# A change to a kernel

A Trainium2 kernel in raw Bass. Each change is traced through the code before it is run; then its result is given, and at the end why.

## The inputs

From the reference program:

~~~python
D_MODEL = 1024
BATCH = 1
SEQ = 1024
DEPTH = 2
DEC_BATCH = 8
DEC_SEQ = 8
PAST_LEN = 256
PAGE_SIZE = 128
N_A_LAYERS = DEPTH // 2
N_B_LAYERS = DEPTH - N_A_LAYERS
CONV_W = 3
D_FF = 4 * D_MODEL
N_HEADS = 16
N_KV = 4
HEAD_DIM = D_MODEL // N_HEADS
GROUP = N_HEADS // N_KV
N_BRANCH = 3
L_CMP = 32
L_SEL = 64
N_SEL = 8
WINDOW = 512
Q_BLOCK = 128
EPS = 1e-6
NEG = -1e30
FORCE = 1e4
kernel_name = 'yoco_shortconv_nsa_step'
_drawn_inputs = setup_inputs
def setup_inputs(seed: int = 0) -> dict:
    key = jax.random.key(seed)
    ks = jax.random.split(key, 24)
    n_pages = PAST_LEN // PAGE_SIZE
    n_used = DEC_BATCH * n_pages
    n_pool = n_used + n_used // 4
    w_buf = min(WINDOW, PAST_LEN)
    row = (2, N_KV, HEAD_DIM)
    def w(k, shape, fan_in):
        return jax.random.normal(k, shape, jnp.float32) * fan_in ** -0.5
    def gain(k, shape):
        return 1.0 + 0.02 * jax.random.normal(k, shape, jnp.float32)
    page_table = jax.random.permutation(ks[0], n_pool)[:n_used].reshape(DEC_BATCH, n_pages).astype(jnp.int32)
    return {
        'x_prompt': jax.random.normal(ks[1], (BATCH, SEQ, D_MODEL), jnp.float32),
        'x_sample': jax.random.normal(ks[2], (DEC_BATCH, DEC_SEQ, D_MODEL), jnp.float32),
        'cache_cmp_kv': jax.random.normal(ks[3], (n_pool, PAGE_SIZE) + row, jnp.float32),
        'cache_slc_kv': jax.random.normal(ks[4], (n_pool, PAGE_SIZE) + row, jnp.float32),
        'cache_win_kv': jax.random.normal(ks[5], (DEC_BATCH, w_buf) + row, jnp.float32),
        'state_conv': jax.random.normal(ks[6], (N_A_LAYERS, DEC_BATCH, CONV_W - 1, D_MODEL), jnp.float32),
        'page_table': page_table,
        'norm1': gain(ks[7], (DEPTH, D_MODEL)),
        'a_w_in': w(ks[8], (N_A_LAYERS, D_MODEL, 3 * D_MODEL), D_MODEL),
        'a_conv_w': w(ks[9], (N_A_LAYERS, CONV_W, D_MODEL), CONV_W),
        'a_w_out': w(ks[10], (N_A_LAYERS, D_MODEL, D_MODEL), D_MODEL),
        'kv_norm': gain(ks[11], (D_MODEL,)),
        'w_kv': w(ks[12], (D_MODEL, N_BRANCH * 2 * N_KV * HEAD_DIM), D_MODEL),
        'kc_norm': gain(ks[13], (HEAD_DIM,)),
        'ks_norm': gain(ks[14], (HEAD_DIM,)),
        'kw_norm': gain(ks[15], (HEAD_DIM,)),
        'b_w_qg': w(ks[16], (N_B_LAYERS, D_MODEL, N_HEADS * HEAD_DIM + N_HEADS * N_BRANCH), D_MODEL),
        'b_q_norm': gain(ks[17], (N_B_LAYERS, HEAD_DIM)),
        'b_w_o': w(ks[18], (N_B_LAYERS, N_HEADS * HEAD_DIM, D_MODEL), N_HEADS * HEAD_DIM),
        'norm2': gain(ks[19], (DEPTH, D_MODEL)),
        'w_up': w(ks[20], (DEPTH, D_MODEL, D_FF), D_MODEL),
        'w_down': w(ks[21], (DEPTH, D_FF, D_MODEL), D_FF),
    }
def setup_inputs(seed=0):
    import zlib
    import numpy as np
    out = dict(_drawn_inputs(seed))
    spreads = {}
    factors = {'kv_norm': 2.798,
     'kc_norm': 105.416,
     'ks_norm': 14.281,
     'kw_norm': 42.524,
     'b_q_norm': 8.0,
     'norm2': 2.824,
     'cache_cmp_kv': 5.678}
    for name, (base, spread) in spreads.items():
        noise = np.random.default_rng([zlib.crc32(name.encode()), seed]).standard_normal(out[name].shape)
        drawn = base * np.exp(spread * noise) if base else spread * noise
        out[name] = __import__('jax').numpy.asarray(drawn.astype(out[name].dtype))
    for name, factor in factors.items():
        out[name] = (out[name] * factor).astype(out[name].dtype)
    return out
~~~

## The kernel

This version passes the check below. Parts that the changes do not touch are left out, as marked.

~~~python
from contextlib import ExitStack
import concourse.bass as bass
import concourse.mybir as mybir
import numpy as np
F32 = mybir.dt.float32
F32R = mybir.dt.float32r
BF16 = mybir.dt.bfloat16
I32 = mybir.dt.int32
ALU = mybir.AluOpType
ACT = mybir.ActivationFunctionType
AX = mybir.AxisListType
P = 128
D = 1024
KC = D // P
TP, TS = 1024, 64
PIECE = 364
T = 3 * PIECE
# ... lines 18 to 20 left out
NS = 8
PAST = 256
NH, NKV, HD = 16, 4, 64
# ... lines 24 to 45 left out
        self.eng, self.sem, self.done, self.start, self.it, self.step = eng, sem, 0, 0, None, 0
# ... lines 47 to 53 left out
        self.it, self.step, self.start = it, step, self.done
# ... lines 55 to 58 left out
        self.done, self.it = self.start + (last - first) * self.step, None
def sp_units(sp, st, lo, hi, looped=True):
# ... lines 61 to 83 left out
def pe_tile(pe, st, hi, lo, chunks, cols, m_set, slot, k_wait=None):
    for k in range(chunks):
        if k_wait is not None:
# ... lines 87 to 94 left out
def pe_unit(pe, st, u, m, slot, stage=None):
# ... lines 96 to 98 left out
    k_wait = None if stage is None else (lambda k: pe.wait_ge(st.h_ready, KC * stage + k + 1))
# ... lines 100 to 112 left out
def dve_recip(dve, st, n):
    dve.wait_ge(st.rt_ready, 3 * n + 3)
    dve.reciprocal(st.rs[:, 0:T], st.rs[:, 0:T]).then_inc(st.rs_ready, 1)
# ... lines 116 to 134 left out
def pool_sumsq(pool, st, n, wait):
    base = 15 * n
    for k in range(KC):
        wait(k)
        if k == 0:
            pool.tensor_tensor(st.sqacc[:, 0:T], st.x[:, 0, 0:T], st.x[:, 0, 0:T], ALU.mult).then_inc(st.sq_sum, 1)
            pool.wait_ge(st.sq_sum, base + 1)
            continue
        pool.tensor_tensor(st.sq[:, 0:T], st.x[:, k, 0:T], st.x[:, k, 0:T], ALU.mult).then_inc(st.sq_sum, 1)
        pool.wait_ge(st.sq_sum, base + 2 * k)
        pool.tensor_tensor(st.sqacc[:, 0:T], st.sqacc[:, 0:T], st.sq[:, 0:T], ALU.add).then_inc(st.sq_sum, 1)
# ... lines 146 to 166 left out
def dve_conv(dve, st):
    w = st.convw
    def body(it, first):
        for j in range(6):
# ... lines 171 to 182 left out
            elif j % 3 == 1:
                dve.wait_ge(st.acc_ready, u + 1)
                dve.wait_ge(st.acc_free, u)
                if not first or par:
                    dve.wait_ge(st.pool_u, 4 * c)
                dve.tensor_tensor(three(st.u0), acc, three(st.cgs), ALU.mult).then_inc(st.acc_free, 1)
            else:
                ue = st.uext[:, par, :]
                us = ue[:, TP + 2:TP + 2 + NS * 10].rearrange("p (s t) -> p s t", t=10)
                zs = st.z[:, TP:TP + TS].rearrange("p (s t) -> p s t", t=8)
# ... lines 193 to 198 left out
                for i in (1, 0):
                    dve.wait_ge(st.conv_z, n0 + (2 if i else 4))
                    dve.scalar_tensor_tensor(out=st.z[:, 0:TP], in0=ue[:, i:TP + i], scalar=cw[i],
                                             in1=st.z[:, 0:TP], op0=ALU.mult, op1=ALU.add).then_inc(st.conv_z, 1)
                    dve.scalar_tensor_tensor(out=zs, in0=us[:, :, i:8 + i], scalar=cw[i],
                                             in1=zs, op0=ALU.mult, op1=ALU.add).then_inc(st.conv_z, 1)
# ... lines 205 to 211 left out
def pool_conv(pool, st):
    def body(it, first):
        for par in range(2):
            c = it * 2 + par
            ue = st.uext[:, par, :]
            us = ue[:, TP + 2:TP + 2 + NS * 10].rearrange("p (s t) -> p s t", t=10)
            if first and par == 0:
                pool.wait_ge(st.rs_ready, 1)
            if not first:
# ... lines 221 to 226 left out
            u0s, rss = (v[:, TP:TP + TS].rearrange("p (s t) -> p s t", t=8) for v in (st.u0, st.rs))
# ... lines 228 to 234 left out
            pool.tensor_tensor(yz, yz, st.rs[:, 0:T], ALU.mult).then_inc(st.yz_ready, 1)
# ... lines 236 to 248 left out
def dve_add(dve, st, u0, m0):
    with dve.Fori(0, 4) as it:
        for j in range(2):
            dve_split_w(dve, st, it * 2 + (u0 + j + 1), (j + 1) % 2)
            dve.wait_ge(st.acc_ready, it * 2 + (m0 + j + 1))
            x = three(st.x[:, bass.ds(it * 2 + j, 1), 0:T], True)
            dve.tensor_tensor(x, st.acc[:, 3 * j:3 * j + 3, 0:PIECE], x, ALU.add).then_inc(st.acc_free, 1)
def pe_mlp(pe, st, u0, m0, h0, stage, norm):
# ... lines 257 to 263 stand in the diff
            for half in range(2):
                m = 4 + (j - 4) * 2 + half
                pe.wait_ge(st.acc_free, s * MLP_M + (m0 + m - 1))
# ... lines 267 to 273 left out
def act_mlp(act, st, u0, m0, h0, norm):
    def body(s, first, last):
        for j in range(8):
            if first and j == 0:
# ... lines 278 to 280 left out
            elif not (first and j == 1) and not (last and j == 7):
# ... lines 282 to 293 left out
def dve_mlp(dve, st, u0, m0, h0, norm):
    def body(s, first, last):
        for j in range(8):
            if first and j == 0:
# ... lines 298 to 300 left out
            elif not (first and j == 1) and not (last and j == 7):
# ... lines 302 to 313 left out
            else:
                for half in range(2):
# ... lines 316 to 318 left out
                    x = three(st.x[:, m - 4, 0:T])
                    dve.tensor_tensor(x, st.acc[:, 3 * (m % 2):3 * (m % 2) + 3, 0:PIECE], x, ALU.add).then_inc(
# ... lines 321 to 325 left out
def three(a, whole=False):
    if whole:
        a = a.rearrange("p a t -> p (a t)")
    return a[:, 0:T].rearrange("p (n t) -> p n t", t=PIECE)
TILES = 9
ROWS = [P] * 8 + [TS]
# ... lines 332 to 335 left out
def pe_rows(pe, st):
    pe.wait_ge(st.sq_sum, 15 * 3)
    for i in range(TILES):
# ... lines 339 to 345 stand in the diff
                  stop=(n == 2 * NS - 1)).then_inc(st.cc_used, 1)
    def second(q):
        r, i = divmod(q, TILES)
        kind, rows = rows_kind(r), ROWS[i]
        if kind == "raw" and i < 8:
# ... lines 351 to 353 left out
            if i == 0 and r == 1:
                pe.wait_ge(st.pool_out, 1)
            pe.matmul(st.aux[:, r, 0:GC], st.pool_p[:, 28 - 4 * i:28 - 4 * i + P], st.krow[:, q % 3, :],
                      start=(i == 0), stop=(i == 7)).then_inc(st.pooled, 1)
        elif kind == "k":
            n = tr_index(q)
            pe.wait_ge(st.kn_ready, kn_index(q) + 1)
            if n < 2:
                pe.wait_ge(st.pool_out, 3)
            else:
                pe.wait_ge(st.kt_evac, n - 1)
            for g in range(NKV):
                ins = pe.transpose(st.aux[0:HD, n % 2, g * rows:(g + 1) * rows],
                                   st.kn[0:rows, q % 3, g * HD:(g + 1) * HD], st.ident[0:rows, 0:rows])
            ins.then_inc(st.kt_ready, 1)
    for q in range(N_G * TILES + 2):
        if q < N_G * TILES:
# ... lines 371 to 376 left out
            for k in range(KC):
# ... lines 378 to 382 left out
                    ins = pe.matmul(st.acc[0:rows, q % 6, 0:cols], h[:, k, i * P:i * P + rows], w[:, k, 0:cols],
                                    start=(k == 0 and n_pass == 0), stop=(k == KC - 1 and n_pass == 2))
# ... lines 385 to 390 stand in the diff
    act.wait_ge(st.row_ss, 1)
    act.activation(st.rrow[:, :], st.aux[:, 0, 0:18].rearrange("p (i b) -> p i b", b=2)[:, :, 0], ACT.Sqrt,
# ... lines 393 to 429 left out
    def kt(q):
        r, i = divmod(q, TILES)
        if rows_kind(r) == "k":
            n, rows = tr_index(q), ROWS[i]
            act.wait_ge(st.kt_ready, n + 1)
            act.activation(st.kt[:, r // 2 - 1, :, i * P:i * P + rows],
                           st.aux[0:HD, n % 2, 0:NKV * rows].rearrange("p (g t) -> p g t", g=NKV),
# ... lines 437 to 449 left out
def dve_rows(dve, st):
# ... lines 451 to 460 left out
    def squares(q):
        r, i = divmod(q, TILES)
        if rows_kind(r) in ("k", "q"):
# ... lines 464 to 468 left out
            dve.tensor_reduce(st.kss[0:rows, q % 3, :], st.ksq[0:rows, :].rearrange("p (g d) -> p g d", d=HD),
                              AX.X, ALU.add).then_inc(st.k_ss, 1)
            dve.wait_ge(st.k_ss, n + 1)
    def norm(q):
        r, i = divmod(q, TILES)
        if rows_kind(r) in ("k", "q"):
# ... lines 475 to 494 left out
            dve.tensor_tensor(out.rearrange("p (g d) -> p g d", d=HD), kn0,
                              st.rgain[0:rows, gain, :].unsqueeze(1).to_broadcast([rows, NKV, HD]),
# ... lines 497 to 505 stand in the diff
            for r in range(2):
                dve.wait_ge(st.pooled, 8 * r + 8)
                dve.tensor_copy(st.means[:, 0, r * GC:(r + 1) * GC], st.aux[:, r, 0:GC]).then_inc(st.pool_out, 1)
# ... lines 509 to 515 left out
    for n, rows in ((0, P), (8, TS)):
        g = st.gates[0:rows, n:(8 if n == 0 else 9), :]
        dve.tensor_scalar(g, g, 1.0, None, ALU.add).then_inc(st.gate, 1)
# ... lines 519 to 521 left out
def row_stores(q):
# ... lines 523 to 527 left out
    if r >= 4:
        n = NS if i == 8 else int(i >= 4)
    return n, "kn" if kind == "k" else "v" if kind == "v" and i < 8 else "krow"
def sp_rows(sp, st):
# ... lines 532 to 543 left out
    for n in range(2 * NS):
        if n >= 4:
            sp.wait_ge(st.cc_used, n - 3)
        sp.dma_start(st.cc[:, n % 4, :], page(sp, st, st.cmp_pool, n)).then_inc(st.cc_in[n % 4], 16)
    sp.dma_start(st.x_spill, st.x[:, :, :]).then_inc(st.spilled, 16)
    for r in range(N_G):
        if r + 1 < N_G:
            load(r + 1)
        for i in range(TILES):
# ... lines 553 to 565 left out
            sem = st.v_out if sem is None else sem[q % 3]
# ... lines 567 to 571 left out
            else:
                for s in range(NS):
                    sp.dma_start(st.s_win[s, PAST - 8:PAST, c:c + GC], src[8 * s:8 * s + 8, :]).then_inc(sem, 16)
class Stores:
    def __init__(self, st):
        self.st, self.before = st, {}
        n = {"kn": [0] * 3, "krow": [0] * 3}
        for q in range(N_G * TILES):
            self.before[q] = {w: tuple(v) for w, v in n.items()}
            k, w = row_stores(q)
# ... lines 582 to 588 stand in the diff
    items = [("qt", 0, 0), ("qt", 0, 1), ("cmp", 0), ("pct", 0), ("pcv", 0)]
# ... lines 590 to 609 stand in the diff
    def __init__(self):
        self.items = schedule()
        self.index = {it: n for n, it in enumerate(self.items)}
        self.units = [it for it in self.items if it[0] in ("u", "su")]
        self.unit = {it: n for n, it in enumerate(self.units)}
        self.pieces, self.first, self.upto = [], {}, {}
        for it in self.units:
            self.first[it] = len(self.pieces)
            blocks = [(j, b) for j in range(self.n_heads(it)) for b in range(self.blocks(it))]
            for c in range(0, len(blocks), 4):
                self.pieces.append(blocks[c:c + 4])
            self.upto[it] = len(self.pieces)
        self.groups = []
        for it in self.units:
            g = self.group_key(it)
            if not self.groups or self.groups[-1] != g:
# ... lines 626 to 631 stand in the diff
                self.last_s[it[1]] = n
    @staticmethod
    def n_heads(it):
# ... lines 635 to 639 left out
    def blocks(it):
        if it[0] == "su":
# ... lines 642 to 646 left out
def heads(st, i):
    if i < 8:
        return lambda h: st.qt[:, i % 2, h, :]
    return lambda h: st.q2h[:, h, :]
def taken(st, eng, n):
    eng.wait_ge(st.set_free[n % 2], n // 2 + 1)
def pe_attention(pe, st, plan):
    def scores(n, it):
        kind, i = it[0], it[1]
        if n >= 2:
            taken(st, pe, n - 2)
# ... lines 658 to 661 left out
        rows = ROWS[i] if kind not in ("su",) else P
        if kind == "qt":
# ... lines 664 to 668 left out
        elif kind == "cmp":
            for half in range(1 if i == 8 else 2):
                taken(st, pe, plan.index[("qt", i, half)])
# ... lines 672 to 680 left out
        elif kind == "pct":
# ... lines 682 to 685 left out
        elif kind == "pcv":
            taken(st, pe, plan.index[("pct", i)])
            nj, vc = (4, st.vc_p) if i < 8 else (8, st.vc_s)
            w = D // nj
            for j in range(nj):
# ... lines 691 to 697 stand in the diff
        elif kind == "u":
            br = it[3]
            nb, b0 = plan.blocks(it), plan.first_block(it)
            masked = br == 0 and i >= 4
            if masked and it[2] == 0:
                taken(st, pe, plan.index[("sel", i)])
# ... lines 704 to 732 left out
        ins.then_inc(st.s_ready, 1)
    def transposes(it):
        taken(st, pe, plan.index[it])
        p = st.p[:, plan.unit[it] % 2, :]
        stride = heads_at_once(it[1])[1] if it[0] == "u" else 0
        for pc in range(plan.first[it], plan.upto[it]):
# ... lines 739 to 741 left out
            for k, (j, b) in enumerate(plan.pieces[pc]):
                w = 8 if it[0] == "su" and b == 2 else P
                ins = pe.transpose(bank[0:w, k * P:(k + 1) * P], p[:, j * stride + b * P:j * stride + b * P + w],
                                   st.ident[:, :])
            ins.then_inc(st.pt_ready, 1)
    def products(it):
        group = plan.group[plan.group_key(it)]
        ob = st.aux[:, group % 2, :]
        if group >= 2:
            pe.wait_ge(st.o_free, group - 1)
        for pc in range(plan.first[it], plan.upto[it]):
            pe.wait_ge(st.pt_taken[pc % 2], pc // 2 + 1)
            pt = st.pt[:, plan.unit[it] % 2, (pc - plan.first[it]) * 512:(pc - plan.first[it] + 1) * 512]
            if it[0] == "u":
                br = it[3]
                for k, (j, b) in enumerate(plan.pieces[pc]):
                    h = it[2] + j
                    col = (br * 4 + h % 4) * HD
                    ins = pe.matmul(ob[:, col:col + HD], pt[:, k * P:(k + 1) * P],
                                    st.v[:, br, plan.first_block(it) + b, (h // 4) * HD:(h // 4 + 1) * HD],
                                    start=(b == 0), stop=(b == plan.blocks(it) - 1))
            else:
                s, br = it[1:]
                for g in range(NKV):
                    for j in range(3):
                        w = 8 if j == 2 else P
                        v = (st.vnew[:, s % 2, br, g * HD:(g + 1) * HD] if j == 2
                             else st.vcc[:, s % 2, br, j, g * HD:(g + 1) * HD])
                        ins = pe.matmul(ob[32 * g:32 * g + 32, br * HD:(br + 1) * HD],
                                        pt[0:w, j * P + 32 * g:j * P + 32 * g + 32], v,
                                        start=(j == 0), stop=(j == 2))
            ins.then_inc(st.pv_done, 1)
    before, before2 = None, None
# ... lines 775 to 781 stand in the diff
        if before is not None:
            transposes(before)
        if before2 is not None:
            products(before2)
        before, before2 = (it if it[0] in ("u", "su") else None), before
def take_pieces(eng, copy, st, plan, it, parity):
    un = plan.unit[it]
    for pc in range(plan.first[it], plan.upto[it]):
        if pc % 2 != parity:
            continue
        eng.wait_ge(st.pt_ready, pc + 1)
        if un >= 2:
            eng.wait_ge(st.pv_done, plan.upto[plan.units[un - 2]])
        a, w = (pc - plan.first[it]) * 512, len(plan.pieces[pc]) * P
        if it[0] == "su":
# ... lines 797 to 800 left out
def act_attention(act, st, plan):
    def copy(out, src):
        return act.activation(out, src, ACT.Copy)
    before, exp_due = None, {}
    for n, it in enumerate(plan.items):
        if it == LAST:
# ... lines 807 to 815 left out
        rows = ROWS[i] if kind != "su" else P
        if kind == "cmp":
            exp_due[min(n + 2, plan.index[("pct", i)])] = i
        elif kind != "pcv":
            act.wait_ge(st.s_ready, n + 1)
        if kind == "qt":
            if i >= 2 and it[2] == 0:
                act.wait_ge(st.s_ready, plan.last_s[i - 2] + 1)
            if i == 8:
                copy(st.q2h[:, :, :], s[0:HD, :].rearrange("p (h t) -> p h t", t=TS))
                copy(st.q2[:, :, :].rearrange("p s (h t) -> p s h t", t=8),
                     s[0:HD, :].rearrange("p (h s t) -> p s h t", h=NH, s=NS)).then_inc(free, 1)
            else:
                copy(st.qt[:, i % 2, 8 * it[2]:8 * it[2] + 8, :],
# ... lines 830 to 832 left out
        elif kind == "pct":
            w = (4 if i < 8 else 8) * rows
            copy(st.q[:, i, 0:w], s[:, 0:w]).then_inc(free, 1)
        elif kind == "ot":
            act.activation(st.hhi[:, :, i * P:i * P + rows],
                           s[:, 0:KC * rows].rearrange("p (c t) -> p c t", c=KC), ACT.Copy).then_inc(st.ot_hi, 1)
        elif kind in ("u", "su"):
            un = plan.unit[it]
            if un >= 2:
                act.wait_ge(st.pt_ready, plan.upto[plan.units[un - 2]])
            group = plan.group[plan.group_key(it)]
            if group >= 2:
                act.wait_ge(st.o_free, group - 1)
            act.wait_ge(st.max_ready, un + 1)
            w = PAST + 8 if kind == "su" else plan.blocks(it) * P
            for j in range(plan.n_heads(it)):
                a = j * heads_at_once(i)[1] if kind == "u" else 0
                col = it[2] if kind == "su" else it[3] * 4 + it[2] % 4 + j
                ins = act.activation(st.p[:, un % 2, a:a + w], s[:, a:a + w], ACT.Exp,
                                     bias=st.nmax[:, un % 4, j:j + 1], accum_out=st.sums[:, group % 2, col:col + 1])
            ins.then_inc(free, 1)
        if before is not None:
            take_pieces(act, copy, st, plan, before, 1)
        before = it if kind in ("u", "su") else None
def pool_attention(pool, st, plan):
# ... lines 858 to 881 left out
    def due_add(group, key):
        pool.wait_ge(st.o_free, group + 1)
        if key[0] == "p":
            i, g = key[1:]
            t = st.comb[:, :]
            o = st.oacc[:, i % 2, g * GC:(g + 1) * GC]
            pool.tensor_tensor(st.comb2[:, :], t[:, 0:GC], t[:, GC:2 * GC], ALU.add).then_inc(st.comb_used, 1)
            pool.wait_ge(st.comb_used, group + 1)
# ... lines 890 to 900 stand in the diff
            i, last = it[1], plan.index[("pct", it[1])]
            order += [(n + 0.5, less_max, (i,)), (min(n + 2, last) + (0.5 if n + 2 < last else -0.4), only_valid, (i,)),
                      (min(n + 3, last) + (0.5 if n + 3 < last else -0.3), over_sum, (i,)),
# ... lines 904 to 913 stand in the diff
        for g in range(NKV):
            ins = pe.transpose(st.aux[0:HD, w, g * rows:(g + 1) * rows], st.kn[0:rows, w, g * HD:(g + 1) * HD],
# ... lines 916 to 922 left out
def prep_dve(dve, st):
# ... lines 924 to 928 left out
    for h in range(4):
        chain(dve.tensor_copy(st.vc_p[32 * h:32 * h + 32, :, h * HD:(h + 1) * HD],
                              st.means[32 * h:32 * h + 32, 0, GC:2 * GC].rearrange("p (g d) -> p g d", d=HD)))
    for h in range(2):
        chain(dve.tensor_copy(st.vc_s[64 * h:64 * h + 64, :, h * HD:(h + 1) * HD],
                              st.means[64 * h:64 * h + 64, 1, GC:2 * GC].rearrange("p (g d) -> p g d", d=HD)))
    for w, rows in ((0, 32), (1, 64)):
        m = st.means[0:rows, w, 0:GC]
        chain(dve.tensor_tensor(st.ksq[0:rows, :], m, m, ALU.mult))
        dve.tensor_reduce(st.kss[0:rows, w, :], st.ksq[0:rows, :].rearrange("p (g d) -> p g d", d=HD), AX.X,
                          ALU.add).then_inc(st.prep_ss, 1)
# ... lines 940 to 949 left out
        src = st.aux[0:HD, w, 0:NKV * rows].rearrange("p (g n) -> p g n", g=NKV)
# ... lines 951 to 955 left out
def dve_attention(dve, st, plan):
    def sums(i):
# ... lines 958 to 961 left out
        dve.tensor_reduce(c, pc, AX.X, ALU.add).then_inc(st.c_sum, 1)
# ... lines 963 to 967 left out
    def choose(i):
        n = i - 4
        dve.wait_ge(st.pc_step, 3 * i + 3)
        if n:
            dve.wait_ge(st.s_ready, plan.index[("sel", i - 1)] + 1)
# ... lines 973 to 976 left out
        dve.tensor_reduce(st.pairs[:, :], st.pc[:, 0:512].rearrange("p (m b) -> p m b", b=2), AX.X,
                          ALU.add).then_inc(st.imp_read, 1)
# ... lines 979 to 981 left out
        chain(dve.tensor_reduce(st.imp[:, :, :], st.pairs[:, :].rearrange("p (g h b) -> p g b h", g=4, h=4), AX.X,
                                ALU.add))
        chain(dve.tensor_tensor(st.imp[:, :, :], st.imp[:, :, :],
                                st.keep[:, n, :].unsqueeze(1).to_broadcast([P, 4, 16]), ALU.mult))
        chain(dve.tensor_tensor(st.imp[:, :, :], st.imp[:, :, :],
                                st.force[:, n, :].unsqueeze(1).to_broadcast([P, 4, 16]), ALU.add))
# ... lines 988 to 994 left out
    def combine(group):
        key = plan.groups[group]
        dve.wait_ge(st.pv_done, plan.upto[plan.last_unit[key]])
        if group:
            dve.wait_ge(st.comb_used, group)
        w = 8 if key[0] == "p" else 2
        rec, coef = st.rec[:, 0:w], st.coef[:, 0:w]
        dve.reciprocal(rec, st.sums[:, group % 2, 0:w]).then_inc(st.coef_step, 1)
        dve.wait_ge(st.coef_step, 2 * group + 1)
        if w == 8:
            i, g = key[1:]
            gate = st.gates[:, i, :].rearrange("p (h b) -> p b h", b=3)[:, 1:3, 4 * g:4 * g + 4]
            dve.tensor_tensor(coef.rearrange("p (b h) -> p b h", b=2), rec.rearrange("p (b h) -> p b h", b=2), gate,
                              ALU.mult).then_inc(st.coef_step, 1)
        else:
            if key[1] == 0:
                dve.wait_ge(st.gs_in, 16 * NH)
            dve.tensor_tensor(coef, rec, st.gs[:, key[1], 1:3], ALU.mult).then_inc(st.coef_step, 1)
        dve.wait_ge(st.coef_step, 2 * group + 2)
        dve.tensor_tensor(st.comb[:, 0:w * HD].rearrange("p (u d) -> p u d", d=HD),
                          st.aux[:, group % 2, 0:w * HD].rearrange("p (u d) -> p u d", d=HD),
                          coef.unsqueeze(2).to_broadcast([P, w, HD]), ALU.mult).then_inc(st.o_free, 1)
        dve.wait_ge(st.o_free, group + 1)
    due = {}
    for n, it in enumerate(plan.items):
        if it[0] == "cmp":
            due.setdefault(min(n + 3, plan.index[("pct", it[1])]), []).append((sums, it[1]))
            if 4 <= it[1] < 8:
                due.setdefault(n + 5, []).append((choose, it[1]))
    for g, key in enumerate(plan.groups):
        due.setdefault(min(plan.index[plan.last_unit[key]] + 4, plan.index[LAST]), []).append((combine, g))
    before = None
    for n in range(len(plan.items)):
        if plan.items[n] == LAST:
# ... lines 1029 to 1032 left out
        it = plan.items[n]
        kind, i = it[0], it[1]
        s, free = st.sets[n % 2], st.set_free[n % 2]
        rows = ROWS[i] if kind != "su" else P
        if kind in ("u", "su", "cmp", "pcv"):
            dve.wait_ge(st.s_ready, n + 1)
        if kind == "cmp":
            nk = 32 if i < 8 else 64
            pc = st.pc[0:rows, 0:NH * nk].rearrange("p (h k) -> p h k", h=NH)
            if i:
                dve.wait_ge(st.s_ready, plan.index[("pct", i - 1)] + 1)
            add = (st.cadd_p[:, i, :] if i < 8 else st.cadd_s[0:rows, :]).unsqueeze(1).to_broadcast([rows, NH, nk])
            dve.tensor_tensor(pc, s[0:rows, 0:NH * nk].rearrange("p (h k) -> p h k", h=NH), add,
                              ALU.add).then_inc(free, 1)
            taken(st, dve, n)
            dve.tensor_reduce(st.cmax[0:rows, :], pc, AX.X, ALU.max).then_inc(st.c_max, 1)
        elif kind == "pcv":
            if i >= 2:
# ... lines 1051 to 1057 stand in the diff
        elif kind in ("u", "su"):
            un = plan.unit[it]
            if kind == "su":
                dve.tensor_tensor(s[:, PAST:PAST + 8], s[:, PAST:PAST + 8], st.smask[:, :], ALU.add).then_inc(
                    st.su_masked, 1)
                dve.wait_ge(st.su_masked, 2 * it[1] + it[2] + 1)
            w = PAST + 8 if kind == "su" else plan.blocks(it) * P
# ... lines 1065 to 1070 left out
        if before is not None:
            take_pieces(dve, dve.tensor_copy, st, plan, before, 0)
        before = it if kind in ("u", "su") else None
def sp_attention(sp, st, plan):
    sp.wait_ge(st.gate, 4)
    sp.dma_start(st.g_dram, st.gates[0:TS, 8, :]).then_inc(st.g_out, 16)
    for w in range(3):
        sp.wait_ge(st.krow_out[w], 16 * st.stores.total["krow"][w])
        sp.wait_ge(st.kn_out[w], 16 * st.stores.total["kn"][w])
    sp.wait_ge(st.v_out, 16 * V_STORES)
    sp.wait_ge(st.g_out, 16)
# ... lines 1082 to 1088 stand in the diff
            sp.wait_ge(st.pv_done, plan.upto[("su", s - 2, 1)])
        sem = st.sc_in[slot]
        for a in range(2):
            sp.dma_start(st.ktc[:, slot, 0, :, a * P:(a + 1) * P],
                         page(sp, st, st.slc_kt, 2 * s + a).rearrange("d (g t) -> d g t", g=NKV)).then_inc(sem, 16)
            sp.dma_start(st.vcc[:, slot, 0, a, :], page(sp, st, st.slc_v, 2 * s + a)).then_inc(sem, 16)
        sp.dma_start(st.ktc[:, slot, 1, :, :], st.win_kt[s]).then_inc(sem, 16)
# ... lines 1096 to 1108 stand in the diff
    r, i = divmod(q, TILES)
    return sum(TILES for s in range(r) if rows_kind(s) in ("k", "q")) + (i if rows_kind(r) in ("k", "q") else 0)
def tr_index(q):
    r, i = divmod(q, TILES)
    return sum(TILES for s in range(r) if rows_kind(s) == "k") + (i if rows_kind(r) == "k" else 0)
# ... lines 1114 to 1141 left out
def build(nc, w_units, w_rows, w_gate, xT, gains, convw, hist, rgain, cmp_pool, slc_kt, slc_v, win_kt, win_v,
          cache_win, page_table, ones, ident, causal, low, onehot, pool_p, pool_s, cadd_p, ok_p, cadd_s, ok_s,
          keep, force, smask, yT, p_cmp, p_slc, p_win, cstT, s_cmp, s_slc, s_win):
    with ExitStack() as ctx:
        class State:
            pass
        st = State()
        st.stores = Stores(st)
        plan = Plan()
        st.w_units, st.w_rows, st.w_gate = w_units, w_rows, w_gate
        st.cmp_pool, st.slc_kt, st.slc_v, st.win_kt, st.win_v = cmp_pool, slc_kt, slc_v, win_kt, win_v
        st.p_rows, st.s_rows, st.p_win, st.s_win = [p_cmp, p_slc], [s_cmp, s_slc], p_win, s_win
        st.x_spill = nc.dram_tensor("x_spill", [P, 8, T], F32, kind="Internal").ap()
        st.g_dram = nc.dram_tensor("g_dram", [TS, 48], F32, kind="Internal").ap()
        st.o_dram = nc.dram_tensor("o_dram", [TS, D], F32, kind="Internal").ap()
        top = [((nc.sbuf_base + 31) // 32) * 32]
        def at(name, shape, dt, offset):
            return nc.alloc_sbuf_tensor_at(name, shape, dt, offset=offset)
# ... lines 1160 to 1162 left out
        def own(name, shape, dt=F32):
            n = (2 if dt is BF16 else 4)
# ... lines 1165 to 1167 left out
        A, B, C, R, E = region(36864), region(2 * 8 * T * 4), region(51200), region(24576), region(31424)
        st.x = at("x", [P, 8, T], F32, A)
        st.q = at("q", [P, TILES, D], F32, A)
# ... lines 1171 to 1177 stand in the diff
        st.hidhi, st.hidlo = at("hidhi", [P, 4, T], F32R, C), at("hidlo", [P, 4, T], F32R, C + 4 * T * 4)
        st.kt = at("kt", [HD, 2, NKV, TP + TS], F32, C)
        st.v = at("v", [P, 2, 8, GC], F32, C + 34816)
        st.const_in = at("const_in", [P, 2, P], F32, C)
        st.onehot_in = at("onehot_in", [16, 16], F32, C + 1024)
        st.raw = at("raw", [P, 2, UNIT], F32, R)
        st.whi, st.wlo = at("whi", [P, 2, UNIT], F32R, R + 8192), at("wlo", [P, 2, UNIT], F32R, R + 16384)
        st.rraw = at("rraw", [P, KC, GC], F32, R)
        st.rhi, st.rlo = at("rhi", [P, KC, GC], F32R, R + 8192), at("rlo", [P, KC, GC], F32R, R + 16384)
        st.p = at("p", [P, 2, D], F32, R)
        st.pt = at("pt", [P, 2, D], F32, R + 8192)
        st.comb = at("comb", [P, 512], F32, R + 16384)
        st.comb2 = at("comb2", [P, GC], F32, R + 18432)
        st.vc_p = at("vc_p", [P, NKV, GC], F32, R + 19456)
        st.pairs = at("pairs", [P, 256], F32, R + 23552)
        W = 4384
        st.sqacc = at("sqacc", [P, 1152], F32, E)
        st.rs = at("rs", [P, T], F32, E + 4608)
        st.z = at("z", [P, T], F32, E + 4608 + W)
        st.sq = at("sq", [P, T], F32, E + 4608 + 2 * W)
        st.cgs = at("cgs", [P, T], F32, E + 4608 + 2 * W)
        st.u0 = at("u0", [P, T], F32, E + 4608 + 3 * W)
        st.uext = at("uext", [P, 2, 1108], F32, E + 4608 + 4 * W)
        st.r = at("r", [P, 2, T], F32, E + 4608 + 2 * W)
        st.r2 = at("r2", [P, 2, T], F32, E + 4608 + 4 * W)
        st.krow = at("krow", [P, 3, GC], F32, E + 4608)
        st.kn = at("kn", [P, 3, GC], F32, E + 7680)
        st.ksq = at("ksq", [P, GC], F32, E + 10752)
        st.kn0 = at("kn0", [P, GC], F32, E + 11776)
        st.kss = at("kss", [P, 3, NKV], F32, E + 12800)
        st.kroot = at("kroot", [P, 3, NKV], F32, E + 12864)
        st.krs = at("krs", [P, NKV], F32, E + 12928)
        st.means = at("means", [P, 2, 512], F32, E + 17760)
        st.rrow = at("rrow", [P, TILES], F32, E + 21856)
        st.nrrow = at("nrrow", [P, TILES], F32, E + 21920)
        st.cc = at("cc", [P, 4, 512], F32, E + 4608 + 4 * W)
        st.qt = at("qt", [HD, 2, NH, P], F32, E)
        st.q2, st.q2h = at("q2", [HD, NS, P], F32, E), at("q2h", [HD, NH, TS], F32, E + 4096)
        st.oacc = at("oacc", [P, 2, D], F32, E + 16384)
        st.pc = at("pc", [P, D], F32, E + 24576)
        st.vc_s = at("vc_s", [P, NKV, P], F32, E + 28672)
        st.ones, st.ident = own("ones", [P, P]), own("ident", [P, P])
        st.gains = own("gains", [P, 5, 8])
        st.convw = own("convw", [P, 8, 3])
        H = region(1088)
        st.hist, st.cst = at("hist", [P, 8, 16], F32, H), at("cst", [P, 8, 18], F32, H + 512)
        st.bias_t = at("bias_t", [16, NKV, P], BF16, H)
        st.eps, st.eps64 = own("eps", [P, 1]), own("eps64", [P, 1])
        st.gates = own("gates", [P, TILES, 48])
        st.rgain = own("rgain", [P, 4, HD])
        st.pool_p, st.pool_s = own("pool_p", [P, 28 + P]), own("pool_s", [P, 60 + P])
        st.identb, st.causal = own("identb", [P, P], BF16), own("causal", [P, P], BF16)
        st.low, st.onehot = own("low", [P, P], BF16), own("onehot", [16, 16], BF16)
        st.cadd_p, st.ok_p = own("cadd_p", [P, 8, 32]), own("ok_p", [P, 8, 32])
        st.cadd_s, st.ok_s = own("cadd_s", [TS, 64]), own("ok_s", [TS, 64])
        st.keep, st.force = own("keep", [P, 4, 16]), own("force", [P, 4, 16])
        st.smask = own("smask", [P, 8])
        st.kct_p, st.kct_s = own("kct_p", [HD, NKV, 32]), own("kct_s", [HD, NKV, 64])
        st.nmax, st.sums = own("nmax", [P, 4, 4]), own("sums", [P, 2, 8])
        st.cmax, st.csum = own("cmax", [P, NH]), own("csum", [P, NH])
        st.rec, st.coef = own("rec", [P, 8]), own("coef", [P, 8])
        st.gs = own("gs", [P, NS, 3])
        st.imp, st.left, st.bias = own("imp", [P, 4, 16]), own("left", [P, 4, 16]), own("bias", [P, 4, 16])
        st.top = own("top", [P, 4, 8])
        st.pages = own("pages", [1, 16], I32)
        st.acc = ctx.enter_context(nc.psum_tensor("acc", [P, 6, 512], F32))
        st.aux = ctx.enter_context(nc.psum_tensor("aux", [P, 2, 512], F32))
        st.sets = [st.acc[:, 2 * i:2 * i + 2, :].rearrange("p a n -> p (a n)") for i in range(2)]
        def sem(name):
            return ctx.enter_context(nc.semaphore(name))
        def sem_ring(name, n):
            return [sem(f"{name}{i}") for i in range(n)]
        st.w_hi, st.w_split, st.acc_ready = sem("w_hi"), sem("w_split"), sem("acc_ready")
        st.acc_free, st.h_hi, st.h_ready = sem("acc_free"), sem("h_hi"), sem("h_ready")
        st.sq_sum, st.ss_ready, st.rt_ready = sem("sq_sum"), sem("ss_ready"), sem("rt_ready")
        st.rs_ready, st.pool_u, st.conv_z = sem("rs_ready"), sem("pool_u"), sem("conv_z")
        st.cst_ready, st.yz_ready, st.sq_ready = sem("cst_ready"), sem("yz_ready"), sem("sq_ready")
        st.hid_hi, st.hid_ready, st.small = sem("hid_hi"), sem("hid_ready"), sem("small")
        st.zeroed, st.stored, st.tiny_done = sem("zeroed"), sem("stored"), sem("tiny_done")
        st.row_ss, st.row_root, st.row_rs0 = sem("row_ss"), sem("row_root"), sem("row_rs0")
        st.row_rs, st.row_evac, st.row_ready = sem("row_rs"), sem("row_evac"), sem("row_ready")
        st.r_raw, st.r_hi, st.r_lo = sem("r_raw"), sem("r_hi"), sem("r_lo")
        st.r_used, st.cc_used, st.pooled = sem("r_used"), sem("cc_used"), sem("pooled")
        st.pool_out, st.k_sq, st.k_ss = sem("pool_out"), sem("k_sq"), sem("k_ss")
        st.k_root, st.k_norm, st.kn_ready = sem("k_root"), sem("k_norm"), sem("kn_ready")
        st.kt_ready, st.kt_evac, st.v_out = sem("kt_ready"), sem("kt_evac"), sem("v_out")
        st.spilled, st.gate, st.prep_step = sem("spilled"), sem("gate"), sem("prep_step")
        st.prep_ss, st.prep_root, st.prep_kn = sem("prep_ss"), sem("prep_root"), sem("prep_kn")
        st.prep_t, st.prep, st.s_ready = sem("prep_t"), sem("prep"), sem("s_ready")
        st.pt_ready, st.pv_done, st.o_free = sem("pt_ready"), sem("pv_done"), sem("o_free")
        st.max_ready, st.su_masked, st.pc_step = sem("max_ready"), sem("su_masked"), sem("pc_step")
# ... lines 1269 to 1277 stand in the diff
        st.krow_out = sem_ring("krow_out", 3)
        st.kn_out = sem_ring("kn_out", 3)
        st.set_free = sem_ring("set_free", 2)
        st.pt_taken = sem_ring("pt_taken", 2)
        st.sc_in = sem_ring("sc_in", 2)
# ... lines 1283 to 1290 left out
        def _(sp):
# ... lines 1292 to 1296 left out
            sp.wait_ge(st.cst_ready, 8)
            sp.dma_start(cstT, st.cst[:]).then_inc(st.stored, 16)
            sp.dma_start(s_win[:, 0:PAST - 8, :], cache_win[:, 8:PAST, :]).then_inc(st.stored, 16)
# ... lines 1300 to 1305 stand in the diff
            sp.wait_ge(st.stored, 48)
        @block.gpsimd
# ... lines 1308 to 1336 left out
        def _(dve):
            for ins in (dve.memset(st.eps[:], EPS), dve.memset(st.eps64[:], HD * EPS),
                        dve.memset(st.sqacc[:, T:1152], 0.0), dve.memset(st.uext[:], 0.0),
                        dve.memset(st.z[:, TP:T], 0.0)):
# ... lines 1341 to 1358 left out
            dve.wait_ge(st.x_back, 16)
# ... lines 1360 to 1363 left out
        def _(pe):
            pe.wait_ge(st.small, small_done)
            pe_conv(pe, st)
            pe_add(pe, st, U_OUT, M_OUT, 1)
            pe_mlp(pe, st, U_MLP0, M_MLP0, 0, 2, 1)
# ... lines 1369 to 1375 stand in the diff
    if kind == "cols":
        k, m = w.shape[0] // P, w.shape[1] // P
        return w.reshape(k, P, m, P).transpose(2, 1, 0, 3).reshape(m, P, UNIT)
def w_all(a_w_in, a_w_out, w_up, w_down, b_w_o):
    w_in = units(np.asarray(a_w_in[0]), "cols")
    conv = np.stack([w_in[8:16], w_in[16:24], w_in[0:8]], 1).reshape(CONV_U, P, UNIT)
    parts = [conv, units(np.asarray(a_w_out[0]), "cols")]
    for layer in range(2):
        up = units(np.asarray(w_up[layer]), "cols").reshape(SLICES, 4, P, UNIT)
        down = np.asarray(w_down[layer]).reshape(SLICES, 4, P, 4, 256).transpose(0, 3, 2, 1, 4).reshape(SLICES, 4, P, UNIT)
        parts.append(np.concatenate([up, down], 1).reshape(SLICES * MLP_U, P, UNIT))
        if layer == 0:
            parts.append(units(np.asarray(b_w_o[0]), "cols"))
    return np.concatenate(parts)
def constants():
# ... lines 1391 to 1398 left out
    ok = (32 * (np.arange(32) + 1) - 1)[None, None] <= t.T[:, :, None]
    c["cadd_p"], c["ok_p"] = np.where(ok, 0, NEG), ok
    m = np.arange(TS)
    ok = m[None] // 8 == m[:, None] // 8
    c["cadd_s"], c["ok_s"] = np.where(ok, 0, NEG), ok
    cur, blk = (t[4:].T // 64)[:, :, None], np.arange(16)[None, None]
# ... lines 1405 to 1408 left out
    return {k: np.ascontiguousarray(v, dtype=np.float32) for k, v in c.items()}
def layout(x_prompt, x_sample, cache_cmp_kv, cache_slc_kv, cache_win_kv, state_conv, page_table, norm1, a_w_in,
# ... lines 1411 to 1417 left out
    x = np.zeros((D, T), x_prompt.dtype)
    x[:, 0:TP], x[:, TP:TP + TS] = x_prompt[0].T, x_sample.reshape(TS, D).T
    pages, w_qg = cache_cmp_kv.shape[0], b_w_qg[0]
    c = constants()
    ins = {
# ... lines 1423 to 1428 left out
        "hist": state_conv[0].reshape(2 * NS, KC, P).transpose(2, 1, 0),
# ... lines 1430 to 1434 left out
        "win_v": cache_win_kv[:, :, 1].reshape(NS, PAST, GC),
        "cache_win": cache_win_kv.reshape(NS, PAST, 2 * GC),
        "page_table": page_table.reshape(1, 2 * NS),
# ... lines 1438 to 1440 left out
    return {k: np.ascontiguousarray(v) for k, v in ins.items()}
OUTS = {"yT": (P, KC, T), "p_cmp": (TP, 512), "p_slc": (TP, 512), "p_win": (512, 512), "cstT": (P, KC, 18),
        "s_cmp": (TS, 512), "s_slc": (TS, 512), "s_win": (NS, PAST, 512)}
def results(r):
    y = r["yT"].transpose(1, 0, 2).reshape(D, T)
    cst = r["cstT"].transpose(2, 1, 0).reshape(18, D)
    row = (2, NKV, HD)
    return (y[:, 0:TP].T.reshape(1, TP, D), y[:, TP:TP + TS].T.reshape(NS, 8, D),
# ... lines 1449 to 1451 left out
def kernel(**inputs):
# ... lines 1453 to 1457 left out
    for name, a in ins.items():
        arrays[f"in_{name}_dram"] = a
        args.append(nc.dram_tensor(f"in_{name}_dram", a.shape, mybir.dt.from_np(a.dtype), kind="ExternalInput").ap())
    for name, shape in OUTS.items():
        args.append(nc.dram_tensor(f"out_{name}_dram", shape, F32, kind="ExternalOutput").ap())
# ... lines 1463 to 1465 left out
~~~

## The check

Each version is built for the chip and then run in the instruction-level simulator with its race detector on. The run must end, and the outputs must be finite and agree with the reference within bounds. A version can fail by a data race, a semaphore race, a deadlock, NaN or inf, wrong values, a read of memory that it has not written, or a refusal by the build. The simulator fills memory that was never written with NaN and refuses most reads of bytes that still belong to an earlier tile.

## Change 1, to the kernel above

~~~diff
--- before.py
+++ after.py
@@ -257,7 +257,7 @@
     def body(s, first):
         for j in range(4):
             pe_unit(pe, st, s * MLP_U + (u0 + j), s * MLP_M + (m0 + j), j % 2, stage if first and j == 0 else None)
-            if first and j == 1:
+            if first and j == 0:
                 pe_sumsq(pe, st, norm)
         for j in range(4, 8):
             pe.wait_ge(st.w_split, s * MLP_U + (u0 + j + 1))
@@ -339,7 +339,7 @@
         ins = pe.matmul(st.aux[:, 0, 2 * i:2 * i + 2], st.sqacc[:, i * P:(i + 1) * P], st.ones[:, 0:2],
                         start=True, stop=True)
     ins.then_inc(st.row_ss, 1)
-    for n in range(2 * NS):
+    def cached(n):
         pe.wait_ge(st.cc_in[n % 4], 16 * (n // 4) + 16)
         off = 60 - (8 * (n // 2) + 4 * (n % 2))
         pe.matmul(st.aux[:, 1, :], st.pool_s[:, off:off + P], st.cc[:, n % 4, :], start=(n == 0),
@@ -385,6 +385,9 @@
                 if i == 8 and k < KC - 1:
                     ins.then_inc(st.r_used, 1)
             ins.then_inc(st.row_ready, 1)
+        if q < NS:
+            cached(2 * q)
+            cached(2 * q + 1)
         if q >= 2:
             second(q - 2)
 def act_rows(act, st):
@@ -497,9 +500,10 @@
                               ALU.mult).then_inc(st.kn_ready, 1)
             dve.wait_ge(st.kn_ready, n + 1)
     split(0)
-    dve.wait_ge(st.cc_used, 2 * NS)
-    dve.tensor_copy(st.means[:, 1, :], st.aux[:, 1, :]).then_inc(st.pool_out, 1)
     for q in range(N_G * TILES + 1):
+        if q == TILES - 1:
+            dve.wait_ge(st.cc_used, 2 * NS)
+            dve.tensor_copy(st.means[:, 1, :], st.aux[:, 1, :]).then_inc(st.pool_out, 1)
         if q == N_KVG * TILES:
             dve_split_x(dve, st, 4, st.x, 3)
         if q == 2 * TILES + 1:
@@ -582,7 +586,7 @@
             if k and w != "v":
                 n[w][q % 3] += k
         self.total = {w: tuple(v) for w, v in n.items()}
-LAST = ("ot", TILES - 1)
+LAST = ("ot", 7)
 def heads_at_once(i):
     return (4, P * (i + 1)) if i < 2 else (2, 4 * P) if i < 4 else (1, 8 * P)
 def schedule():
@@ -590,20 +594,22 @@
     for i in range(8):
         n_heads = heads_at_once(i)[0]
         units = [("u", i, h, br) for g in range(NKV) for br in (1, 0) for h in range(4 * g, 4 * g + 4, n_heads)]
-        at = {8: (0, 1, 2, 4, 5, 7), 16: (1, 2, 4, 6, 9, 13), 32: (5, 6, 10, 8, 20, 26)}[len(units)]
+        if i < 7:
+            at = {8: (0, 1, 2, 4, 5, 7), 16: (1, 2, 4, 6, 9, 13), 32: (5, 6, 10, 8, 20, 26)}[len(units)]
+            after = [("qt", i + 1, 0), ("qt", i + 1, 1), ("cmp", i + 1), ("ot", i - 1), ("pct", i + 1), ("pcv", i + 1)]
+        else:
+            samples = [[("su", s, 0), ("su", s, 1)] for s in range(NS)]
+            after = [("qt", 8, 0), ("cmp", 8), ("ot", 6), ("pct", 8), ("pcv", 8)]
+            after += [x for s in samples for x in s] + [("ot", 8)]
+            at = (0, 3, 5, 6) + (7,) * 5 + (15,) * 6 + (23,) * 6 + (30,)
         between = {}
-        for n, it in zip(at, (("qt", i + 1, 0), ("qt", i + 1, 1), ("cmp", i + 1), ("ot", i - 1), ("pct", i + 1),
-                              ("pcv", i + 1))):
-            if it[1] >= 0 and it != ("qt", 8, 1):
+        for n, it in zip(at, after):
+            if it[1] >= 0:
                 between.setdefault(n, []).append(it)
         if i >= 4:
             between.setdefault(1, []).append(("sel", i))
         for n, unit in enumerate(units):
             items += [unit] + between.get(n, [])
-    for s in range(NS):
-        items += [("su", s, 0), ("su", s, 1)]
-        if s == 3:
-            items.append(("ot", 7))
     items.append(LAST)
     return items
 class Plan:
@@ -626,6 +632,7 @@
                 self.groups.append(g)
         self.group = {g: n for n, g in enumerate(self.groups)}
         self.last_unit = {self.group_key(it): it for it in self.units}
+        self.ot = [it[1] for it in self.items if it[0] == "ot"]
         self.last_s = {}
         for n, it in enumerate(self.items):
             if it[0] in ("u", "cmp"):
@@ -691,7 +698,10 @@
                 ins = pe.matmul(s[0:rows, j * w:(j + 1) * w], st.q[:, i, j * rows:(j + 1) * rows],
                                 vc[:, j if i < 8 else j // 2, :], start=True, stop=True)
         elif kind == "ot":
-            pe.wait_ge(st.o_added, 4 * (i + 1) if i < 8 else 33)
+            if i < 8:
+                pe.wait_ge(st.o_added, 4 * (i + 1))
+            else:
+                pe.wait_ge(st.s_added, 1)
             for c in range(KC):
                 ins = pe.transpose(s[:, c * rows:(c + 1) * rows], st.oacc[0:rows, i % 2, c * P:(c + 1) * P],
                                    st.ident[0:rows, 0:rows])
@@ -775,7 +785,8 @@
     for n, it in enumerate(plan.items):
         if it == LAST:
             transposes(before)
-            products(before2)
+            if before2 is not None:
+                products(before2)
             products(before)
             before, before2 = None, None
         scores(n, it)
@@ -890,11 +901,14 @@
             if g == 0:
                 taken(st, pool, plan.index[("pcv", i)])
             pool.tensor_tensor(o, o, st.comb2[:, :], ALU.add).then_inc(st.o_added, 1)
-            pool.wait_ge(st.o_added, group + 1)
+            pool.wait_ge(st.o_added, 4 * i + g + 1)
         else:
             s = key[1]
-            pool.tensor_tensor(st.osm[:, s, :], st.comb[:, 0:HD], st.comb[:, HD:2 * HD], ALU.add).then_inc(
+            pool.tensor_tensor(st.osm[:, s, 7 * P:7 * P + HD], st.comb[:, 0:HD], st.comb[:, HD:2 * HD], ALU.add).then_inc(
                 st.comb_used, 1)
+    def samples_add():
+        pool.wait_ge(st.osr_in, 16)
+        pool.tensor_tensor(st.oacc[0:TS, 0, :], st.oacc[0:TS, 0, :], st.osr[:, :], ALU.add).then_inc(st.s_added, 1)
     order = []
     for n, it in enumerate(plan.items):
         if it[0] == "cmp":
@@ -904,10 +918,9 @@
                       ((n + 5.5) if 4 <= i < 8 else min(n + 3, last) + (0.6 if n + 3 < last else -0.2), times_gate, (i,))]
     order += [(min(plan.index[plan.last_unit[key]] + 4.4, plan.index[LAST] - 0.1), due_add, (g, key))
               for g, key in enumerate(plan.groups)]
+    order.append((plan.index[("ot", 8)] - 0.5, samples_add, ()))
     for _, step, args in sorted(order, key=lambda x: x[0]):
         step(*args)
-    pool.wait_ge(st.osr_in, 16)
-    pool.tensor_tensor(st.oacc[0:TS, 0, :], st.oacc[0:TS, 0, :], st.osr[:, :], ALU.add).then_inc(st.o_added, 1)
 def prep_pe(pe, st):
     for w, rows in ((0, 32), (1, 64)):
         pe.wait_ge(st.prep_kn, w + 1)
@@ -1051,7 +1064,7 @@
                 dve.wait_ge(st.s_ready, plan.index[("ot", i - 2)] + 1)
             dve.tensor_copy(st.oacc[0:rows, i % 2, :], s[0:rows, :]).then_inc(free, 1)
         elif kind == "ot":
-            dve.wait_ge(st.ot_hi, i + 1)
+            dve.wait_ge(st.ot_hi, plan.ot.index(i) + 1)
             cols = slice(i * P, i * P + rows)
             dve.tensor_tensor(st.hlo[:, :, cols], s[:, 0:KC * rows].rearrange("p (c t) -> p c t", c=KC),
                               st.hhi[:, :, cols].bitcast(F32), ALU.subtract).then_inc(free, 1)
@@ -1082,7 +1095,7 @@
     for h in range(NH):
         sp.dma_start(st.gs[8 * h:8 * h + 8, :, :],
                      st.g_dram.rearrange("(s t) (h b) -> h t s b", t=8, b=3)[h]).then_inc(st.gs_in, 16)
-    sp.wait_ge(st.s_ready, plan.index[("qt", 8, 0)] + 1)
+    sp.wait_ge(st.s_ready, max(plan.index[("qt", 7, 1)], plan.index[("pcv", 6)]) + 1)
     for s in range(NS):
         slot = s % 2
         if s >= 2:
@@ -1096,13 +1109,13 @@
         sp.dma_start(st.vcc[:, slot, 1, :, :], st.win_v[s].rearrange("(a p) c -> p a c", p=P)).then_inc(sem, 16)
         sp.dma_start(st.vnew[:, slot, 0, :], st.s_rows[1][8 * s:8 * s + 8, GC:2 * GC]).then_inc(sem, 16)
         sp.dma_start(st.vnew[:, slot, 1, :], st.s_win[s, PAST - 8:PAST, GC:2 * GC]).then_inc(sem, 16)
-    sp.wait_ge(st.comb_used, len(plan.groups))
+    sp.wait_ge(st.comb_used, plan.group[("s", NS - 1)] + 1)
     for h in range(NH):
         sp.dma_start(st.o_dram.rearrange("(s t) (h d) -> h t s d", t=8, d=HD)[h],
-                     st.osm[8 * h:8 * h + 8, :, :]).then_inc(st.osm_out, 16)
+                     st.osm[8 * h:8 * h + 8, :, 7 * P:7 * P + HD]).then_inc(st.osm_out, 16)
     sp.wait_ge(st.osm_out, 16 * NH)
     sp.dma_start(st.osr[:, :], st.o_dram).then_inc(st.osr_in, 16)
-    sp.wait_ge(st.o_added, 33)
+    sp.wait_ge(st.s_added, 1)
     sp.dma_start(st.x[:, :, :], st.x_spill).then_inc(st.x_back, 16)
 SC_LOADS = 8
 def kn_index(q):
@@ -1171,7 +1184,7 @@
         st.ktc = at("ktc", [HD, 2, 2, NKV, PAST], F32, A)
         st.vcc = at("vcc", [P, 2, 2, 2, GC], F32, A + 16384)
         st.vnew = at("vnew", [8, 2, 2, GC], F32, A + 24576)
-        st.osm = at("osm", [P, NS, HD], F32, A + 28672)
+        st.osm = at("osm", [P, 8, T], F32, B)
         st.osr = at("osr", [TS, D], F32, A + 32768)
         st.hhi, st.hlo = at("hhi", [P, 8, T], F32R, B), at("hlo", [P, 8, T], F32R, B + 8 * T * 4)
         st.yz = at("yz", [P, 8, T], F32, C)
@@ -1269,9 +1282,9 @@
         st.pc_exp, st.pc_ready, st.c_max = sem("pc_exp"), sem("pc_ready"), sem("c_max")
         st.c_sum, st.imp_read, st.imp_step = sem("c_sum"), sem("imp_read"), sem("imp_step")
         st.bias_ready, st.comb_used, st.o_added = sem("bias_ready"), sem("comb_used"), sem("o_added")
-        st.ot_hi, st.g_out, st.gs_in = sem("ot_hi"), sem("g_out"), sem("gs_in")
-        st.coef_step, st.osm_out, st.osr_in = sem("coef_step"), sem("osm_out"), sem("osr_in")
-        st.x_back = sem("x_back")
+        st.s_added, st.ot_hi, st.g_out = sem("s_added"), sem("ot_hi"), sem("g_out")
+        st.gs_in, st.coef_step, st.osm_out = sem("gs_in"), sem("coef_step"), sem("osm_out")
+        st.osr_in, st.x_back = sem("osr_in"), sem("x_back")
         st.w_raw = sem_ring("w_raw", 2)
         st.x_in = sem_ring("x_in", 8)
         st.cc_in = sem_ring("cc_in", 4)
@@ -1300,6 +1313,7 @@
             sp.wait_ge(st.small, small_done)
             sp_rows(sp, st)
             sp_attention(sp, st, plan)
+            sp.wait_ge(st.pt_ready, len(plan.pieces))
             sp_units(sp, st, U_WO, U_END)
             sp.wait_ge(st.acc_free, M_END)
             sp.dma_start(yT, st.x[:]).then_inc(st.stored, 16)
@@ -1369,7 +1383,7 @@
             pe_rows(pe, st)
             prep_pe(pe, st)
             pe_attention(pe, st, plan)
-            taken(st, pe, plan.index[("ot", 8)])
+            taken(st, pe, plan.index[LAST])
             pe_add(pe, st, U_WO, M_WO, None)
             pe_mlp(pe, st, U_MLP1, M_MLP1, 4 * SLICES, 5, 2)
 def units(w, kind):
~~~

### Trace

1. Hunks in order.
- `pe_mlp`: `pe_sumsq` follows unit 0 instead of unit 1.
- `pe_rows`: the 16 pooled-cache matmuls become `cached(n)`, two per q for q 0 to 7; `aux` bank 1, `cc_in`, `cc_used`.
- `dve_rows`: the `means[:, 1, :]` copy moves to q = 8; `pool_out`.
- `LAST`, `schedule`: sample units go inside tile 7; ot8 comes before ot7. `plan.ot` is new.
- PE/Pool: ot8 waits on the new `s_added`; `o_added` counts only prompt groups; `samples_add` is placed in Pool's order.
- `osm` moves to region B (over `hhi`), columns 896 to 959.
- SP: earlier sample loads, new `comb_used` threshold, x reload on `s_added`, a `pt_ready` wait before `sp_units`.
- PE: `taken(LAST)`.

2. `pe_sumsq` earlier. Could it need something that unit 1 supplied? Its body is left out. It follows Pool's `sq_sum`, which derives from x, and feeds `rt_ready`. Unit 1 produces only an `acc` slot. Its weight split runs on ACT and DVE, and a split for unit 1 needs the slot of the unit before unit 0, already consumed. The move removes a predecessor of ss_ready; the printed lines give no cycle.

3. `cached` against SP. SP issues the cc loads n = 0..15 with `sp.wait_ge(st.cc_used, n - 3)`, and only afterwards `x_spill` and the row stores. Can PE stall on a row store before feeding `cc_used`? n = 15 needs `cc_used` 12, so `cached(11)`, issued at q = 5. Before it PE runs rows q = 0..5 in the six `acc` slots, and `second(0)` to `second(2)`, which use krow slots 0, 1, 2. The first slot reuse is q = 3, consumed by `second(3)`, issued at q = 5 after `cached(11)`. The margin is exact but suffices. The `load(0)` lines are left out; the loop loads r + 1, so r = 0 is loaded before it.

4. Bank 1 of `aux`. Does another matmul enter the open group n = 0..15? During q ≤ 7, `second` runs on r = 0, writing `aux[:, 0, 0:GC]`, bank 0. The PSUM page makes the zero region one bank, so the `start` in bank 0 leaves bank 1's bits alone. r = 1 starts with `second(9)` at q = 11, behind `pe.wait_ge(st.pool_out, 1)`. DVE's copy at q = 8 waits `cc_used` 16, from `cached(15)` at q = 7. The two later copies at q = 19 still take `pool_out` to 3. `means` keeps its bytes and no row buffer overlaps `cc` (E+22144 to E+30336).

5. Schedule for i = 7. `at` has 4+5+6+6+1 = 22 entries; `after` has 5+16+1 = 22. Order: u0, qt8, u1, sel7, u2, u3, cmp8, u4, u5, ot6, u6, pct8, u7, pcv8, s0, s1, u8–u15, s2–s4, u16–u23, s5–s7, u24–u30, ot8, u31, ot7. Each g owns 8 units, so no prompt group is split: 28 = (7,0), 29, 30 = s0, s1, 31 = (7,1), 32–34, 35, 36–38 = s5–s7, 39 = (7,3).

6. `qt` slot 0 versus `q2`/`q2h` (same bytes). qt8 comes after u0 of tile 7; ACT waits `plan.last_s[i - 2] + 1`, the last tile 6 scores. Tile 7 uses slot 1. pcv8 writes `oacc[:, 0]` after DVE's wait for ot6, which precedes it. cmp8 waits for pct7 before rewriting `pc`.

7. Short groups: can ACT and DVE block each other? Let k be the index of su(0,0); s1 occupies k+2 and k+3, u8 is k+4. ACT at k+4 (group 31) waits `o_free` 30, so combine(29), due on DVE at k+5. DVE's iteration k+4 needs scores k+4 and the pieces of k+3, whose exponentials need only `o_free` 29, combine(28), due at k+2. Combine(29) needs products that PE issues at k+3. No cycle. At u15 = k+11: su(3,0) = k+14 waits for combine(31), due k+15, whose products are at k+13; DVE's k+14 takes pieces of k+13 only. No cycle either. The lines that run `due` are left out.

8. Counters. `o_added` takes one increment per prompt group, so (7,1) waits 4·7+1+1 = 30, the thirtieth increment; ot7 needs 32. `comb_used` keeps one per group in Pool order, so SP's threshold 38+1 = 39 means s7 is added. `ot_hi`: ot8 has position 7, waits 8; ot7 waits 9.

9. ot8 chain. With su(7,1) = k', combine(38) is due at k'+4, its add at k'+4.4, ot8 at k'+8, `samples_add` at k'+7.5. The chain is Pool add, SP to `o_dram`, `osr`, `samples_add`, `s_added`, PE. Everything before needs PE only through k'+4, issued before ot8. Group 39 is added after `samples_add` and DVE combines it at LAST. PE at LAST: `before` is u31, `before2` is None since ot8 preceded; the guard handles that. `products(u31)` needs `o_free` 38, satisfied earlier.

10. `osm` over `hhi`. Bytes shared: columns 896–959 of each of the 8 planes. Who else writes them? Within attention, only ot7 (`i * P` = 896). ACT's write waits for PE's ot7 scores, which PE issues after ot8, which waits `s_added`, behind `osm_out` and `osr_in`. Tile 6 ends at column 896 and ot8 starts at 1024. Each of the 8 sample slices is written on 128 partitions before the DMA reads it. Row-phase matmul reads of `hhi` precede attention on PE.

11. Region A. `ktc` covers q tiles 0–3, `vcc` 4–5, `vnew` tile 6 (A+24576 to 28672). SP now waits for both qt(7,1) and pcv(6); pcv(0) to pcv(6) are the last readers of tiles 0–6. Tile 7 is untouched now that `osm` left it. `osr` covers tile 8, read last by pcv8, long before s7. The x reload waits `s_added`, after Pool read `osr` and PE finished s7.

12. Region R. `raw` overlaps `p`; could SP overwrite p before u31 is transposed, now that `s_added` comes before u31? `sp.wait_ge(st.pt_ready, len(plan.pieces))` closes it. `whi` overlaps `pt`: ACT reaches it after ot7's `s_ready`, issued behind `products(u31)`. `wlo` overlaps `comb`, `comb2`: DVE passes ot7, whose scores waited `o_added` 32.

13. PE's exit: `taken(LAST)` covers ot7 and ot8 (indices n and n−2, same semaphore), u31's set having been taken by its transposes. Thus `hhi`, `hlo` are complete.

14. Weighing: no fault emerged. The riskiest new access is SP's write of `raw` over `p` while u31 is still in flight, closed by the `pt_ready` wait; next is `osm` inside `hhi`, closed by PE's `s_added` wait before ot8. Residual doubt lies in the left-out `pe_sumsq` and `due` lines. A pass is expected.

Verdict before the run: it passes the check (chance of passing: 84 in 100).

### Result

The version passed the check.

## Why change 1 passed

A near version deadlocked:

~~~text
DeadlockException: Deadlock detected!
simulate(): machine quiescent with 42 timeline(s) still parked — deadlock:
  core 0 I-1105: parked on SemWait { wait: SyncWait { sync_type: semaphore, id: 151, ant_name: Some("pt_ready"), wait_mode: sem_ge_imm, wait_value: Some(360), wait_reg: None }, receive_overhead_ns: 0 }
  core 0 I-1632: parked on SemWait { wait: SyncWait { sync_type: semaphore, id: 153, ant_name: Some("o_free"), wait_mode: sem_ge_imm, wait_value: Some(40), wait_reg: None }, receive_overhead_ns: 35 }
[cut]
~~~

From that version to this one:

~~~diff
--- before.py
+++ after.py
@@ -602,5 +602,5 @@
             after = [("qt", 8, 0), ("cmp", 8), ("ot", 6), ("pct", 8), ("pcv", 8)]
             after += [x for s in samples for x in s] + [("ot", 8)]
-            at = (0, 3, 5, 6) + (7,) * 5 + (15,) * 4 + (23,) * 8 + (30,)
+            at = (0, 3, 5, 6) + (7,) * 5 + (15,) * 6 + (23,) * 6 + (30,)
         between = {}
         for n, it in zip(at, after):
@@ -1065,5 +1065,5 @@
             dve.tensor_copy(st.oacc[0:rows, i % 2, :], s[0:rows, :]).then_inc(free, 1)
         elif kind == "ot":
-            dve.wait_ge(st.ot_hi, i + 1)
+            dve.wait_ge(st.ot_hi, plan.ot.index(i) + 1)
             cols = slice(i * P, i * P + rows)
             dve.tensor_tensor(st.hlo[:, :, cols], s[:, 0:KC * rows].rearrange("p (c t) -> p c t", c=KC),
~~~

The fragile place is the reversed order of the last two tiles: the schedule puts ("ot", 8) before ("ot", 7). ACT's `.then_inc(st.ot_hi, 1)` counts in issue order, so ot8 is the eighth increment. `dve.wait_ge(st.ot_hi, plan.ot.index(i) + 1)` makes DVE wait for 8 at ot8 and 9 at ot7. This rule comes from the code.

The near version kept `dve.wait_ge(st.ot_hi, i + 1)`, which asks for 9 at ot8. The ninth increment belongs to ot7. DVE stops at ot8, before taking its pieces of u30 and before the maxima of u31. PE issues the scores of u31, then blocks in `products(u30)` on `pt_taken`, so it never transposes u31 or issues ot7. ACT lacks `max_ready` for u31. The cycle closes. The other line that differs, `at`, only moves s4 from after u23 to after u15; ot8 stands before ot7 with either tuple, so the wrong count does not depend on it.

The message fits: `o_free` 40 is likely Pool's `pool.wait_ge(st.o_free, group + 1)` for group 39, and `pt_ready` 360 likely SP's wait on `len(plan.pieces)`. SP being there means `s_added` had arrived, so PE's ot8 had its inputs. The cut message names neither DVE nor `ot_hi`.

In the kernel before the change, `i + 1` was right because the ot items ran in order 0 to 8.

On a chip. No chip run of this version is shown, and a pass in the simulator leaves that open.

The trace in hindsight. Step 8 decided it: "ot8 has position 7, waits 8; ot7 waits 9" is exactly the count the near version got wrong. Step 9's chain and step 13's last sets also recount correctly.



Step 2 (`pe_sumsq`) and the `due` placement in step 7 rested on left-out lines. The pass settles these doubts for the simulator only. The trace ranked `raw` over `p` as riskiest; the near run shows the `ot_hi` count was at least as delicate.

To carry over. When a change reorders scheduled items, recheck every wait whose threshold is computed from the item's number: a counting semaphore that takes one increment per item, like `ot_hi` here, follows issue order, so its threshold must follow the item's position among the counted items in the new order.
